# A change to a kernel

A Trainium2 kernel in Tile for eight cores. Each change is traced through the code before it is run; then its result is given, and at the end why.

## The inputs

From the reference program:

~~~python
D_MODEL = 2048
BATCH = 1
SEQ = 512
DEPTH = 1
CHUNK = 64
N_META = 16
SSM_WIDTH = D_MODEL // 2
SSM_GROUP = 16
SSM_GROUPS = SSM_WIDTH // SSM_GROUP
SSM_STATE = 64
SB_WIDTH = D_MODEL // 2
SB_HEADS = 8
SB_HEAD_DIM = SB_WIDTH // SB_HEADS
Q_BLOCK = 128
IN_WIDTH = 2 * SSM_WIDTH + 4 * SB_WIDTH
DEEPNORM_ALPHA = (2.0 * DEPTH) ** 0.25
DEEPNORM_BETA = (8.0 * DEPTH) ** -0.25
LN_EPS = 1e-5
DT_MIN = 1e-3
DT_MAX = 1e-1
kernel_name = "hybrid_s5_stickbreaking_gated_deepnorm"
~~~

The reference program's inputs, by name, type and shape, before any split over the cores:

~~~text
x: bfloat16 [1, 512, 2048]
meta_tokens: bfloat16 [16, 2048]
w_in: bfloat16 [1, 2048, 6144]
ssm_lambda_re: bfloat16 [1, 64, 64]
ssm_lambda_im: bfloat16 [1, 64, 64]
ssm_log_dt: bfloat16 [1, 64]
ssm_b_re: bfloat16 [1, 64, 64, 16]
ssm_b_im: bfloat16 [1, 64, 64, 16]
ssm_c_re: bfloat16 [1, 64, 16, 64]
ssm_c_im: bfloat16 [1, 64, 16, 64]
ssm_d: bfloat16 [1, 64, 16]
w_glu: bfloat16 [1, 1024, 2048]
b_glu: bfloat16 [1, 2048]
w_branch_ssm: bfloat16 [1, 1024, 2048]
w_branch_sb: bfloat16 [1, 1024, 2048]
w_gate: bfloat16 [1, 2048, 4096]
b_gate: bfloat16 [1, 4096]
w_out: bfloat16 [1, 2048, 2048]
ln_gain: bfloat16 [1, 2048]
ln_bias: bfloat16 [1, 2048]
~~~

## The kernel

This version passes the check below.

~~~python
import math
import concourse.bass as bass
from concourse import mybir
BF = mybir.dt.bfloat16
F32 = mybir.dt.float32
AF = mybir.ActivationFunctionType
OP = mybir.AluOpType
ALL = ("core_a", "core_b", "hbm")
ALPHA = 2.0 ** 0.25
EPS = 1e-5
TWO_PI = 2.0 * math.pi
C1 = 6.28125
C2 = TWO_PI - C1
MAGIC = 12582912.0
PI_SAFE = 3.1415925
NCH = 65
def input_shard_spec():
    return {
        "x": (None, None, ALL),
        "meta_tokens": (None, ALL),
        "ssm_lambda_re": (None, ALL, None),
        "ssm_lambda_im": (None, ALL, None),
        "ssm_log_dt": (None, ALL),
        "ssm_b_re": (None, ALL, None, None),
        "ssm_b_im": (None, ALL, None, None),
        "ssm_c_re": (None, ALL, None, None),
        "ssm_c_im": (None, ALL, None, None),
        "ssm_d": (None, ALL, None),
        "w_branch_ssm": (None, None, ALL),
        "w_branch_sb": (None, None, ALL),
        "w_out": (None, None, ALL),
        "ln_gain": (None, ALL),
        "ln_bias": (None, ALL),
    }
def kernel(tc, ins, outs):
    nc = tc.nc
    x = ins["x"]
    out = outs[0]
    w_in = ins["w_in"]
    V, S, G, PE, SP = nc.vector, nc.scalar, nc.gpsimd, nc.tensor, nc.sync
    groups = [list(range(8))]
    with (
        tc.sbuf_pool(name="wt", bufs=1) as wt,
        tc.sbuf_pool(name="ac", bufs=1) as ac,
        tc.sbuf_pool(name="tm", bufs=2) as tm,
        tc.psum_pool(name="mm", bufs=3) as mm,
        tc.psum_pool(name="aux", bufs=3) as aux,
        tc.psum_pool(name="px", bufs=1) as px,
    ):
        z_all = ac.tile([128, 8, 512], BF, name="z_all")
        s_all = ac.tile([128, 8, 512], BF, name="s_all")
        o_all = ac.tile([128, 8, 512], BF, name="o_all")
        xT = ac.tile([128, 8, 2, 528], BF, name="xT")
        xpiece = [(c, a, b) for c in range(2) for a, b in ((16, 272), (272, 528))]
        shared = [z_all, s_all, o_all]
        cc_guard = tc.collective(replica_groups=groups, shared_outs=[t[:] for t in [*shared, xT]], sems=len(shared) + 5)
        cc = cc_guard.__enter__()
        if True:
            sem_of = {id(t): s for t, s in zip(shared, cc.sems)}
            def allgather(dst, src):
                s = sem_of[id(dst)]
                inc = cc.remote_dma_broadcast_einops(dst[:], src, remote_sem=s, repeat="R p f -> S p R f")
                cc.wait_inc(s, inc, acquire=[dst[:]])
            xc = ac.tile([128, 4, 256], BF, name="xc")
            xv = x[0].rearrange("(t p) d -> p t d", p=128)
            S.dma_start(out=xc[:, 0:2, :], in_=xv[:, 0:2, :])
            SP.dma_start(out=xc[:, 2:4, :], in_=xv[:, 2:4, :])
            pid = nc.partition_id()
            ms = tc.manual_schedule(engines={mybir.EngineType.DVE, mybir.EngineType.Pool, mybir.EngineType.PE, mybir.EngineType.Activation, mybir.EngineType.SP})
            ms.__enter__()
            pp_guard = tc.sbuf_pool(name="pp", bufs=1)
            pp = pp_guard.__enter__()
            zero = ac.tile([128, 528], BF, name="zero")
            V.memset(zero[:], 0.0)
            ident = ac.tile([128, 128], BF, name="ident")
            G.memset(ident[:], 0.0)
            G.affine_select(
                out=ident[:], in_=ident[:], compare_op=OP.not_equal, fill=1.0, base=0, pattern=[[-1, 128]],
                channel_multiplier=1,
            )
            swp = ac.tile([128, 128], BF, name="swp")
            V.tensor_copy(swp[:, 0:64], ident[:, 64:128])
            V.tensor_copy(swp[:, 64:128], ident[:, 0:64])
            sgn = ac.tile([128, 1], F32, name="sgn")
            V.memset(sgn[0:64], 1.0)
            V.memset(sgn[64:128], -1.0)
            blk = ac.tile([128, 8, 16], BF, name="blk")
            G.memset(blk[:], 1.0)
            G.affine_select(
                out=blk[:], in_=blk[:], compare_op=OP.is_ge, fill=0.0, base=0, pattern=[[-16, 8], [0, 16]],
                channel_multiplier=1,
            )
            G.affine_select(
                out=blk[:], in_=blk[:], compare_op=OP.is_ge, fill=0.0, base=15, pattern=[[16, 8], [0, 16]],
                channel_multiplier=-1,
            )
            emask = [ac.tile([128, 1], F32, name=f"emask{e}") for e in range(2)]
            for e in range(2):
                V.tensor_reduce(
                    out=emask[e][:], in_=blk[:].rearrange("p (q e) c -> p q e c", e=2)[:, :, e, 0:1],
                    axis=mybir.AxisListType.XY, op=OP.max,
                )
            nio = ac.tile([128, NCH], F32, name="nio")
            G.iota(nio[:], pattern=[[1, NCH]], base=0, channel_multiplier=0, allow_small_or_imprecise_dtypes=True)
            mt_sb = ac.tile([16, 256], BF, name="mt_sb")
            w6 = [(pp if i in (0, 2, 3) else wt).tile([128, 16, 128], BF, name=f"w6_{i}") for i in range(6)]
            def load_w6(i, c):
                SP.dma_start(
                    out=w6[i][:].rearrange("p (r c) n -> p r c n", c=2)[:, :, c, :],
                    in_=w_in[0, :, bass.ds(pid * 128 + i * 1024, 128)].rearrange(
                        "(r c p) n -> p r c n", p=128, c=2
                    )[:, :, c, :],
                )
            nat = pp.tile([16, 128], BF, name="nat")
            natb = pp.tile([7, 128], BF, name="natb")
            ldt = ac.tile([128, 8], BF, name="ldt")
            bs1 = pp.tile([128, 8, 16], BF, name="bs1")
            cn1 = pp.tile([128, 128], BF, name="cn1")
            cn2 = pp.tile([128, 128], BF, name="cn2")
            br = ins["ssm_b_re"][0].rearrange("g p c -> p g c")
            bi = ins["ssm_b_im"][0].rearrange("g p c -> p g c")
            cr = ins["ssm_c_re"][0].rearrange("g c p -> (g c) p")
            ci = ins["ssm_c_im"][0].rearrange("g c p -> (g c) p")
            wg = wt.tile([128, 16, 2, 256], BF, name="wg")
            def load_wg(i, c):
                SP.dma_start(
                    out=wg[:].rearrange("p (r c) i n -> p r c i n", c=2)[:, :, c, i, :],
                    in_=ins["w_gate"][0, :, bass.ds(pid * 256 + i * 2048, 256)].rearrange(
                        "(r c p) n -> p r c n", p=128, c=2
                    )[:, :, c, :],
                )
            S.dma_start(out=nat[0:8, 0:64], in_=ins["ssm_lambda_re"][0])
            S.dma_start(out=nat[8:16, 0:64], in_=ins["ssm_lambda_im"][0])
            S.dma_start(out=ldt[:], in_=ins["ssm_log_dt"][0].partition_broadcast(128))
            S.dma_start(out=mt_sb[:], in_=ins["meta_tokens"][:, :])
            load_w6(0, 0)
            SP.dma_start(out=bs1[0:64], in_=br)
            SP.dma_start(out=bs1[64:128], in_=bi)
            SP.dma_start(out=cn1[:, 0:64], in_=cr)
            SP.dma_start(out=cn1[:, 64:128], in_=ci)
            load_wg(0, 0)
            load_w6(0, 1)
            SP.dma_start(
                out=natb[0:2, :],
                in_=ins["b_glu"].rearrange("o (i c) -> (o i) c", i=2)[:, bass.ds(pid * 128, 128)],
            )
            for i in range(2):
                SP.dma_start(
                    out=natb[2 + 2 * i : 4 + 2 * i, :],
                    in_=ins["b_gate"][0, bass.ds(pid * 256 + i * 2048, 256)].rearrange("(h p) -> h p", p=128),
                )
            SP.dma_start(out=natb[6:7, :], in_=ins["ssm_d"].rearrange("o g c -> o (g c)"))
            load_wg(0, 1)
            for i in (2, 3, 4, 5, 1):
                load_w6(i, 0)
                load_w6(i, 1)
            wl = wt.tile([128, 8, 2, 128], BF, name="wl")
            for i in range(2):
                SP.dma_start(
                    out=wl[:, :, i, :],
                    in_=ins["w_glu"][0, :, bass.ds(pid * 128 + i * 1024, 128)].rearrange("(k p) c -> p k c", p=128),
                )
            load_wg(1, 0)
            load_wg(1, 1)
            wbb = wt.tile([128, 8, 256], BF, name="wbb")
            SP.dma_start(out=wbb[:], in_=ins["w_branch_sb"][0].rearrange("(k p) c -> p k c", p=128))
            wbs = wt.tile([128, 8, 256], BF, name="wbs")
            SP.dma_start(out=wbs[:], in_=ins["w_branch_ssm"][0].rearrange("(k p) c -> p k c", p=128))
            wo = wt.tile([128, 16, 256], BF, name="wo")
            SP.dma_start(out=wo[:], in_=ins["w_out"][0].rearrange("(k p) c -> p k c", p=128))
            gain = ac.tile([128, 256], BF, name="gain")
            SP.dma_start(out=gain[:], in_=ins["ln_gain"][0].partition_broadcast(128))
            beta = ac.tile([128, 256], BF, name="beta")
            SP.dma_start(out=beta[:], in_=ins["ln_bias"][0].partition_broadcast(128))
            mine = ac.tile([128, 2, 528], BF, name="mine")
            warm = aux.tile([128, 512], F32, name="aux", tag="aux")
            def warm_up(n):
                for _ in range(n):
                    PE.matmul(warm[:], lhsT=zero[:, 0:128], rhs=zero[:, 0:512], start=True, stop=True)
            pu = mm.tile([128, 512], F32, name="mm", tag="mm")
            pm = px.tile([128, 3, 16], F32, name="pm")
            WT = [ac.tile([128, 8, 128], BF, name=f"WT{e}") for e in range(2)]
            CP = ac.tile([128, 8, 8, 32], BF, name="CP")
            MT = ac.tile([128, 8, 128], BF, name="MT")
            COS = ac.tile([128, 8, NCH], F32, name="COS")
            SSIN = ac.tile([128, 8, NCH], F32, name="SSIN")
            RD = ac.tile([128, 8, NCH], F32, name="RD")
            W = pp.tile([128, 8, 128], BF, name="W")
            X1b = pp.tile([128, 128], BF, name="X1b")
            CW = pp.tile([128, 8, 128], BF, name="CW")
            par = ac.tile([128, 16], F32, name="par")
            bia = ac.tile([128, 7], F32, name="bia")
            hbias = ac.tile([128, 5], F32, name="hbias")
            def small(name, n=8):
                return ac.tile([128, n], F32, name=name)
            ra = pp.tile([128, 8, NCH], F32, name="ra")
            ka = pp.tile([128, 8, NCH], F32, name="ka")
            hpi = ac.tile([128, 1], F32, name="hpi")
            V.memset(hpi[:], math.pi / 2)
            def prep():
                pt = aux.tile([128, 24], BF, name="aux", tag="aux")
                PE.transpose(pt[:, 0:16], nat[:], ident[0:16, 0:16])
                V.tensor_copy(par[:], pt[:, 0:16])
                LR, LI = par[:, 0:8], par[:, 8:16]
                DT = small("DT")
                S.activation(DT[:], ldt[:], AF.Exp)
                yield
                xl = small("xl")
                th = small("th")
                V.tensor_tensor(th[:], LI, DT[:], OP.mult)
                V.tensor_tensor(xl[:], LR, DT[:], OP.mult)
                mag = small("mag")
                S.activation(mag[:], xl[:], AF.Exp)
                r8 = small("r8")
                S.activation(r8[:], xl[:], AF.Exp, scale=8.0)
                kt = small("kt")
                rth = small("rth")
                den = small("den")
                t8 = small("t8")
                V.tensor_scalar(kt[:], th[:], 1.0 / TWO_PI, MAGIC, OP.mult, OP.add)
                V.tensor_tensor(den[:], LR, LR, OP.mult)
                V.tensor_scalar(kt[:], kt[:], -MAGIC, None, OP.add)
                V.tensor_tensor(t8[:], LI, LI, OP.mult)
                V.scalar_tensor_tensor(rth[:], kt[:], -C1, th[:], OP.mult, OP.add)
                V.tensor_tensor(den[:], den[:], t8[:], OP.add)
                V.scalar_tensor_tensor(rth[:], kt[:], -C2, rth[:], OP.mult, OP.add)
                V.reciprocal(den[:], den[:])
                V.tensor_scalar(rth[:], rth[:], PI_SAFE, -PI_SAFE, OP.min, OP.max)
                V.scalar_tensor_tensor(kt[:], rth[:], -1.0, rth[:], OP.mult, OP.max)
                yield
                sn = small("sn")
                cs = small("cs")
                S.activation(cs[:], kt[:], AF.Sin, scale=-1.0, bias=hpi[:])
                S.activation(sn[:], rth[:], AF.Sin)
                pbs = aux.tile([128, 8, 16], F32, name="aux", tag="aux")
                PE.matmul(pbs[:], lhsT=swp[:], rhs=bs1[:], start=True, stop=True)
                p8 = small("p8")
                k8 = small("k8")
                PR = ac.tile([128, 9, 8], F32, name="PR")
                PI = ac.tile([128, 9, 8], F32, name="PI")
                V.tensor_scalar(k8[:], rth[:], 8.0 / TWO_PI, MAGIC, OP.mult, OP.add)
                V.memset(PR[:, 0, :], 1.0)
                V.memset(PI[:, 0, :], 0.0)
                V.tensor_scalar(k8[:], k8[:], -MAGIC, None, OP.add)
                bs2 = pp.tile([128, 8, 16], F32, name="bs2")
                V.tensor_scalar(bs2[:], pbs[:], sgn[:], -1.0, OP.mult, OP.mult)
                V.scalar_tensor_tensor(p8[:], rth[:], 8.0 / TWO_PI, k8[:], OP.mult, OP.subtract)
                G.tensor_tensor(
                    ra[:], p8[:].unsqueeze(2).to_broadcast([128, 8, NCH]),
                    nio[:].unsqueeze(1).to_broadcast([128, 8, NCH]), OP.mult,
                )
                G.tensor_scalar(ka[:], ra[:], MAGIC, None, OP.add)
                G.tensor_scalar(ka[:], ka[:], -MAGIC, None, OP.add)
                G.tensor_tensor(ra[:], ra[:], ka[:], OP.subtract)
                S.activation(SSIN[0:64], ra[0:64], AF.Sin, scale=2.0 * PI_SAFE)
                S.activation(SSIN[64:128], ra[64:128], AF.Sin, scale=-2.0 * PI_SAFE)
                S.activation(ka[:], ra[:], AF.Abs)
                S.activation(COS[:], ka[:], AF.Sin, scale=-TWO_PI, bias=hpi[:])
                V.tensor_copy(cn2[:, 0:64], cn1[:, 64:128])
                V.tensor_copy(cn2[:, 64:128], cn1[:, 0:64])
                yield
                V.tensor_tensor(PR[:, 1, :], mag[:], cs[:], OP.mult)
                V.tensor_tensor(PI[:, 1, :], mag[:], sn[:], OP.mult)
                nr = small("nr")
                fr = small("fr")
                fi = small("fi")
                w4 = ac.tile([128, 4, 8], F32, name="w4")
                ft = [
                    lambda: V.tensor_scalar(nr[:], PR[:, 1, :], -1.0, None, OP.add),
                    lambda: V.tensor_tensor(w4[:, 0, :], PI[:, 1, :], LI, OP.mult),
                    lambda: V.tensor_tensor(w4[:, 1, :], PI[:, 1, :], LR, OP.mult),
                    lambda: V.tensor_tensor(w4[:, 2, :], nr[:], LR, OP.mult),
                    lambda: V.tensor_tensor(w4[:, 3, :], nr[:], LI, OP.mult),
                    lambda: V.tensor_tensor(fr[:], w4[:, 2, :], w4[:, 0, :], OP.add),
                    lambda: V.tensor_tensor(fi[:], w4[:, 1, :], w4[:, 3, :], OP.subtract),
                    lambda: V.tensor_tensor(fr[:], fr[:], den[:], OP.mult),
                    lambda: V.tensor_tensor(fi[:], fi[:], den[:], OP.mult),
                ]
                tq = [ac.tile([128, 4, 8], F32, name=f"tq{i}") for i in range(4)]
                for m in (1, 2, 4):
                    br_ = PR[:, m : m + 1, :].to_broadcast([128, m, 8])
                    bi_ = PI[:, m : m + 1, :].to_broadcast([128, m, 8])
                    ar_, ai_ = PR[:, 1 : m + 1, :], PI[:, 1 : m + 1, :]
                    for t_, a_, b_ in ((0, ar_, br_), (1, ai_, bi_), (2, ar_, bi_), (3, ai_, br_)):
                        V.tensor_tensor(tq[t_][:, 0:m, :], a_, b_, OP.mult)
                    for f_ in ft[:2]:
                        f_()
                    V.tensor_tensor(PR[:, m + 1 : 2 * m + 1, :], tq[0][:, 0:m, :], tq[1][:, 0:m, :], OP.subtract)
                    V.tensor_tensor(PI[:, m + 1 : 2 * m + 1, :], tq[2][:, 0:m, :], tq[3][:, 0:m, :], OP.add)
                    for f_ in ft[2:3]:
                        f_()
                    ft = ft[3:]
                X1 = ac.tile([128, 8, 16], F32, name="X1")
                X2 = pp.tile([128, 8, 16], F32, name="X2")
                xt = [pp.tile([128, 8, 16], F32, name=f"xt{i}") for i in range(2)]
                fr_b = fr[:].unsqueeze(2).to_broadcast([128, 8, 16])
                fi_b = fi[:].unsqueeze(2).to_broadcast([128, 8, 16])
                V.tensor_tensor(X1[:], bs1[:], fr_b, OP.mult)
                V.tensor_tensor(xt[0][:], bs2[:], fi_b, OP.mult)
                V.tensor_tensor(X2[:], bs2[:], fr_b, OP.mult)
                V.tensor_tensor(xt[1][:], bs1[:], fi_b, OP.mult)
                V.tensor_tensor(X1[:], X1[:], xt[0][:], OP.add)
                V.tensor_tensor(X2[:], X2[:], xt[1][:], OP.subtract)
                wa = pp.tile([128, 8, 8, 16], F32, name="wa")
                wb = pp.tile([128, 8, 8, 16], F32, name="wb")
                sh4 = [128, 8, 8, 16]
                V.tensor_tensor(
                    wa[:], PR[:, 7::-1, :].unsqueeze(3).to_broadcast(sh4), X1[:].unsqueeze(1).to_broadcast(sh4), OP.mult
                )
                V.tensor_tensor(
                    wb[:], PI[:, 7::-1, :].unsqueeze(3).to_broadcast(sh4), X2[:].unsqueeze(1).to_broadcast(sh4), OP.mult
                )
                V.tensor_tensor(
                    W[:].rearrange("p j (g c) -> p j g c", c=16), wa[:], wb[:], OP.add
                )
                V.tensor_copy(X1b[:], X1[:].rearrange("p g c -> p (g c)"))
                yield
                pc = aux.tile([128, 2, 128], BF, name="aux", tag="aux")
                PE.transpose(pc[:, 0, :], cn1[:], ident[:])
                PE.transpose(pc[:, 1, :], cn2[:], ident[:])
                Y1 = pp.tile([128, 8, 16], F32, name="Y1")
                Y2 = pp.tile([128, 8, 16], F32, name="Y2")
                V.tensor_scalar(Y1[:].rearrange("p g c -> p (g c)"), pc[:, 0, :], sgn[:], None, OP.mult)
                V.tensor_scalar(Y2[:].rearrange("p g c -> p (g c)"), pc[:, 1, :], -1.0, None, OP.mult)
                ca = pp.tile([128, 8, 9, 16], F32, name="ca")
                cb = pp.tile([128, 8, 9, 16], F32, name="cb")
                sh9 = [128, 8, 9, 16]
                G.tensor_tensor(
                    ca[:], PR[:].rearrange("p k g -> p g k").unsqueeze(3).to_broadcast(sh9),
                    Y1[:].unsqueeze(2).to_broadcast(sh9), OP.mult,
                )
                G.tensor_tensor(
                    cb[:], PI[:].rearrange("p k g -> p g k").unsqueeze(3).to_broadcast(sh9),
                    Y2[:].unsqueeze(2).to_broadcast(sh9), OP.mult,
                )
                yield
                V.tensor_copy(RD[:], r8[:].unsqueeze(2).to_broadcast([128, 8, NCH]))
                V.memset(RD[:, :, 0:1], 0.0)
                V.tensor_tensor(
                    CW[:].rearrange("p g (k c) -> p g k c", c=16), ca[:, :, 0:8, :], cb[:, :, 0:8, :], OP.add
                )
                yield
                for e in range(2):
                    G.tensor_tensor(
                        CP[:].rearrange("p (q e) j m -> p q e j m", e=2)[:, :, e, :, 16 * e : 16 * e + 16],
                        ca[:].rearrange("p (q e) k c -> p q e k c", e=2)[:, :, e, 1:9, :],
                        cb[:].rearrange("p (q e) k c -> p q e k c", e=2)[:, :, e, 1:9, :],
                        OP.add,
                    )
            def own_transposed(i):
                c, a, b = xpiece[i]
                pxt = aux.tile([128, 256], BF, name="aux", tag="aux")
                for t in range(2):
                    PE.transpose(
                        pxt[:, t * 128 : 128 + t * 128], xc[:, 2 * (i % 2) + t, c * 128 : (c + 1) * 128], ident[:]
                    )
                return mine[:, c, a:b], pxt[:]
            def send_own(k, dst, src):
                s = cc.sems[len(shared) + k]
                inc = cc.remote_dma_broadcast_einops(dst, src, remote_sem=s, repeat=SEND[len(src.shape)])
                cc.wait_inc(s, inc, acquire=[dst])
            SEND = {2: "R p f -> S p R f", 3: "R p c f -> S p R c f"}
            def send_piece(i):
                c, a, b = xpiece[i]
                send_own(i, xT[:, :, c, a:b], mine[:, c, a:b])
            def partial(p, wslice, c, h, r0=0, r1=8):
                t0, n = (0, 512) if h is None else (256 * h, 256)
                for r in range(r0, r1):
                    PE.matmul(
                        p[:, t0 : t0 + n], lhsT=wslice(2 * r + c), rhs=xT[:, r, c, 16 + t0 : 16 + t0 + n],
                        start=(c == 0 and not h and r == 0), stop=(c == 1 and h != 0 and r == 7),
                        skip_group_check=True,
                    )
            def proj(wslice):
                p = mm.tile([128, 512], F32, name="mm", tag="mm")
                partial(p, wslice, 0, None)
                partial(p, wslice, 1, None)
                return p
            def meta(i, wi):
                for k in range(16):
                    PE.matmul(
                        pm[:, i, :], lhsT=w6[wi][:, k, :], rhs=xT[:, k // 2, k % 2, 0:16], start=k == 0, stop=k == 15
                    )
            u_sb = ac.tile([128, 528], BF, name="u_sb")
            q_sb = ac.tile([128, 512], BF, name="q_sb")
            k_sb = ac.tile([128, 528], BF, name="k_sb")
            gt = [[ac.tile([128, 512], F32, name=f"gt0{h}") for h in range(2)], [None, None]]
            def wu(k):
                return w6[0][:, k, :]
            def wgate(i, h):
                return lambda k: wg[:, k, i, h * 128 : (h + 1) * 128]
            warm_up(5)
            V.tensor_copy(*own_transposed(0))
            V.tensor_copy(*own_transposed(2))
            V.tensor_copy(nat[0:16, 64:128], nat[0:16, 0:64])
            send_piece(0)
            steps = prep()
            next(steps)
            warm_up(2)
            next(steps)
            for i in (1, 3):
                o_, p_ = own_transposed(i)
                S.activation(o_, p_, AF.Copy)
            pmt = aux.tile([128, 2, 16], BF, name="aux", tag="aux")
            for c in range(2):
                PE.transpose(pmt[:, c, :], mt_sb[:, c * 128 : (c + 1) * 128], ident[0:16, 0:16])
            S.activation(mine[:, :, 0:16], pmt[:], AF.Copy)
            for i in (1, 2, 3):
                send_piece(i)
            send_own(4, xT[:, :, :, 0:16], mine[:, :, 0:16])
            next(steps)
            next(steps)
            pg0 = [mm.tile([128, 512], F32, name="mm", tag="mm") for h in range(2)]
            V.memset(CP[:], 0.0)
            for tk in range(2):
                partial(pu, wu, 0, tk)
                for h in range(2):
                    partial(pg0[h], wgate(0, h), 0, tk)
            next(steps)
            ptb = aux.tile([128, 24], BF, name="aux", tag="aux")
            PE.transpose(ptb[:, 0:7], natb[:], ident[0:7, 0:7])
            S.activation(bia[:], ptb[:, 0:7], AF.Copy)
            S.activation(hbias[:], ptb[:, 1:6], AF.Copy, scale=0.5)
            partial(pu, wu, 1, 0)
            partial(pu, wu, 1, 1)
            meta(0, 0)
            S.activation(u_sb[:, 16:528], pu[:], AF.Copy)
            S.activation(u_sb[:, 0:16], pm[:, 0, :], AF.Copy)
            for hf in range(2):
                pw = aux.tile([128, 4, 128], BF, name="aux", tag="aux")
                for j in range(4):
                    PE.transpose(pw[:, j, :], W[:, 4 * hf + j, :], ident[:])
                V.tensor_scalar(WT[0][:, 4 * hf : 4 * hf + 4, :], pw[:], emask[0][:], None, OP.mult)
                S.activation(WT[1][:, 4 * hf : 4 * hf + 4, :], pw[:], AF.Copy, scale=emask[1][:])
            partial(pg0[0], wgate(0, 0), 1, None)
            S.activation(gt[0][0][:], pg0[0][:], AF.Tanh, scale=0.5, bias=hbias[:, 1:2])
            next(steps)
            next(steps, None)
            uv = u_sb[:].rearrange("p (n j) -> p n j", j=8)
            Sb = ac.tile([128, 8, NCH], BF, name="Sb")
            g0 = ac.tile([128, 8, NCH], F32, name="g0")
            g1 = ac.tile([128, 8, NCH], F32, name="g1")
            St = [aux.tile([128, 2, NCH], F32, name="aux", tag="aux") for q in range(3)]
            St.append(mm.tile([128, 2, NCH], F32, name="mm", tag="mm"))
            for e in range(2):
                for j in range(8):
                    for q in range(4):
                        PE.matmul(
                            St[q][:, e, :], lhsT=WT[e][32 * q : 32 * q + 32, j, :],
                            rhs=uv[32 * q : 32 * q + 32, 0:NCH, j], start=j == 0, stop=j == 7,
                        )
            for q in range(4):
                S.activation(Sb[:, 2 * q : 2 * q + 2, :], St[q][:], AF.Copy)
                V.tensor_tensor(g0[:, 2 * q : 2 * q + 2, :], St[q][:], COS[:, 2 * q : 2 * q + 2, :], OP.mult)
            partial(pg0[1], wgate(0, 1), 1, None)
            S.activation(gt[0][1][:], pg0[1][:], AF.Tanh, scale=0.5, bias=hbias[:, 2:3])
            for hf in range(2):
                pr = aux.tile([128, 4, 128], F32, name="aux", tag="aux")
                for g in range(4):
                    PE.matmul(pr[:, g, :], lhsT=X1b[:], rhs=CW[:, 4 * hf + g, :], start=True, stop=True)
                V.tensor_tensor(
                    MT[:].rearrange("p d (g c) -> p d g c", c=16)[:, :, 4 * hf : 4 * hf + 4, :],
                    pr[:].rearrange("p g (d c) -> p d g c", c=16),
                    blk[:, 4 * hf : 4 * hf + 4, :].unsqueeze(1).to_broadcast([128, 8, 4, 16]),
                    OP.mult,
                )
            V.scalar_tensor_tensor(MT[:, 0, :], ident[:], bia[:, 6:7], MT[:, 0, :], OP.mult, OP.add)
            pq = mm.tile([128, 512], F32, name="mm", tag="mm")
            partial(pq, lambda k: w6[2][:, k, :], 0, None)
            for hf in range(2):
                sw = aux.tile([128, 4, NCH], F32, name="aux", tag="aux")
                PE.matmul(sw[:], lhsT=swp[:], rhs=Sb[:, 4 * hf : 4 * hf + 4, :], start=True, stop=True)
                V.tensor_tensor(g1[:, 4 * hf : 4 * hf + 4, :], sw[:], SSIN[:, 4 * hf : 4 * hf + 4, :], OP.mult)
            py = px.tile([128, 64, 8], F32, name="py", tag="py")
            for d in range(8):
                PE.matmul(
                    py[:, :, d:8], lhsT=MT[:, d, :], rhs=uv[:, 2:66, 0 : 8 - d], start=d == 0, stop=False,
                    skip_group_check=True,
                )
            V.tensor_tensor(g0[:], g0[:], g1[:], OP.add)
            flat = "p g n -> p (g n)"
            V.tensor_tensor_scan(
                g1[:].rearrange(flat), RD[:].rearrange(flat), g0[:].rearrange(flat), 0.0, OP.mult, OP.add
            )
            Pt = ac.tile([128, 8, 64], BF, name="Pt")
            Qt = ac.tile([128, 8, 64], BF, name="Qt")
            V.tensor_tensor(Qt[:], g1[:, :, 1:NCH], SSIN[:, :, 1:NCH], OP.mult)
            V.tensor_tensor(Pt[:], g1[:, :, 1:NCH], COS[:, :, 1:NCH], OP.mult)
            partial(pq, lambda k: w6[2][:, k, :], 1, None)
            S.activation(q_sb[:], pq[:], AF.Copy)
            pk = mm.tile([128, 512], F32, name="mm", tag="mm")
            partial(pk, lambda k: w6[3][:, k, :], 0, None)
            ph = aux.tile([128, 8, 64], F32, name="aux", tag="aux")
            PE.matmul(ph[:], lhsT=swp[:], rhs=Qt[:], start=True, stop=False)
            PE.matmul(ph[:], lhsT=ident[:], rhs=Pt[:], start=False, stop=True)
            Hb = ac.tile([128, 8, 64], BF, name="Hb")
            S.activation(Hb[:], ph[:], AF.Copy)
            partial(pk, lambda k: w6[3][:, k, :], 1, None)
            meta(1, 3)
            S.activation(k_sb[:, 16:528], pk[:], AF.Copy)
            S.activation(k_sb[:, 0:16], pm[:, 1, :], AF.Copy)
            for j in range(8):
                for g in range(8):
                    q = g // 2
                    PE.matmul(
                        py[32 * q : 32 * q + 32, :, j], lhsT=CP[:, g, j, :], rhs=Hb[:, g, :], start=False,
                        stop=(g % 2 == 1), skip_group_check=True, tile_position=(0, 32 * q),
                    )
            z_sb = ac.tile([128, 512], BF, name="z_sb")
            S.activation(z_sb[:], py[:].rearrange("p n j -> p (n j)"), AF.Gelu_apprx_tanh)
            allgather(z_all, z_sb[:])
            pp_guard.__exit__(None, None, None)
            lp_guard = tc.sbuf_pool(name="lp", bufs=1, reuse_waits="tile")
            lp = lp_guard.__enter__()
            pv = proj(lambda k: w6[4][:, k, :])
            meta(2, 4)
            vT = lp.tile([128, 640], BF, name="vT")
            V.memset(vT[:, 528:640], 0.0)
            S.activation(vT[:, 16:528], pv[:], AF.Copy, scale=2.0)
            S.activation(vT[:, 0:16], pm[:, 2, :], AF.Copy, scale=2.0)
            tts = []
            att = lp.tile([128, 1344], F32, name="att")
            a0 = 0
            for i in range(4):
                K = 144 + 128 * i
                tt = att[:, a0 : a0 + K]
                a0 += K
                tts.append(tt)
                for c0 in range(0, K, 264):
                    c1 = min(K, c0 + 264) if K > 400 else K
                    if c0 and K <= 400:
                        break
                    pz = aux.tile([128, 512], F32, name="aux", tag="aux")
                    PE.matmul(
                        pz[:, 0 : c1 - c0], lhsT=q_sb[:, i * 128 : (i + 1) * 128], rhs=k_sb[:, c0:c1],
                        start=True, stop=True,
                    )
                    S.activation(tt[:, c0:c1], pz[:, 0 : c1 - c0], AF.Tanh, scale=0.5 / math.sqrt(128.0))
                G.affine_select(
                    out=tt[:, K - 128 : K], in_=tt[:, K - 128 : K], compare_op=OP.is_gt, fill=-1.0, base=0,
                    pattern=[[-1, 128]], channel_multiplier=1,
                )
            ats = []
            for i in range(4):
                K = 144 + 128 * i
                nb = i + 2
                tt = tts[i]
                V.tensor_scalar(tt[:, 0:K], tt[:, 0:K], -0.5, 0.5, OP.mult, OP.add)
                it = tm.tile([128, 529], F32, name="att_i")
                V.memset(it[:, K : K + 1], 1.0)
                V.tensor_tensor_scan(
                    it[:, 0:K][:, ::-1], tt[:, 0:K][:, ::-1], zero[:, 0:K], 1.0,
                    OP.mult, OP.add,
                )
                at = lp.tile([128, nb * 128], BF, name=f"att_a{i}")
                ats.append(at)
                G.memset(at[:, K : nb * 128], 0.0)
                V.tensor_tensor(at[:, 0:K], it[:, 1 : K + 1], it[:, 0:K], OP.subtract)
            v_sb = lp.tile([128, 5, 128], BF, name="v_sb")
            pvt = aux.tile([128, 5, 128], BF, name="aux", tag="aux")
            for b in range(5):
                PE.transpose(pvt[:, b, :], vT[:, b * 128 : (b + 1) * 128], ident[:])
            S.activation(v_sb[:], pvt[:], AF.Copy)
            pg = proj(lambda k: w6[5][:, k, :])
            tg2 = lp.tile([128, 512], F32, name="tg2", tag="tga")
            S.activation(tg2[:], pg[:], AF.Tanh, scale=0.5)
            sgb = lp.tile([128, 512], F32, name="sgb", tag="tgb")
            V.scalar_tensor_tensor(sgb[:], tg2[:], 1.0, pg[:], OP.add, OP.mult)
            po = px.tile([128, 64, 8], F32, name="po", tag="py")[:].rearrange("p n j -> p (n j)")
            aTs = []
            def transpose_weights(i):
                nb = i + 2
                pat = aux.tile([128, 5, 128], BF, name="aux", tag="aux")
                for b in range(nb):
                    PE.transpose(pat[:, b, :], ats[i][:, b * 128 : (b + 1) * 128], ident[:])
                aT = lp.tile([128, nb, 128], BF, name=f"att_aT{i}")
                S.activation(aT[:], pat[:, 0:nb, :], AF.Copy)
                aTs.append(aT)
            pg1 = mm.tile([128, 512], F32, name="mm", tag="mm")
            for i in range(3):
                transpose_weights(i)
            partial(pg1, lambda k: w6[1][:, k, :], 0, None)
            transpose_weights(3)
            partial(pg1, lambda k: w6[1][:, k, :], 1, None)
            tg1 = lp.tile([128, 512], F32, name="tg1", tag="tga")
            S.activation(tg1[:], pg1[:], AF.Tanh, scale=0.5)
            for i in range(4):
                nb = i + 2
                for b in range(nb):
                    PE.matmul(
                        po[:, i * 128 : (i + 1) * 128], lhsT=v_sb[:, b, :], rhs=aTs[i][:, b, :], start=b == 0,
                        stop=b == nb - 1,
                    )
            ob = lp.tile([128, 512], BF, name="ob")
            V.tensor_tensor(ob[:], po, sgb[:], OP.mult)
            allgather(o_all, ob[:])
            sgs = lp.tile([128, 512], F32, name="sgs")
            V.scalar_tensor_tensor(sgs[:], tg1[:], 1.0, pg1[:], OP.add, OP.mult)
            pb = mm.tile([128, 512], F32, name="mm", tag="mm")
            for r in range(8):
                PE.matmul(pb[:], lhsT=wl[:, r, 1, :], rhs=z_all[:, r, :], start=r == 0, stop=r == 7)
            tB = lp.tile([128, 512], F32, name="tB", tag="tga")
            S.activation(tB[:], pb[:], AF.Tanh, scale=0.5, bias=hbias[:, 0:1])
            V.scalar_tensor_tensor(tB[:], tB[:], 1.0, sgs[:], OP.add, OP.mult)
            pa = mm.tile([128, 512], F32, name="mm", tag="mm")
            for r in range(8):
                PE.matmul(pa[:], lhsT=wl[:, r, 0, :], rhs=z_all[:, r, :], start=r == 0, stop=r == 7)
            s_sb = lp.tile([128, 512], BF, name="s_sb")
            V.scalar_tensor_tensor(s_sb[:], pa[:], bia[:, 0:1], tB[:], OP.add, OP.mult)
            allgather(s_all, s_sb[:])
            for h in range(2):
                gt[1][h] = lp.tile([128, 512], F32, name=f"gt1{h}")
            def gate1(c0, c1):
                for h in range(2):
                    p = mm.tile([128, 512], F32, name="mm", tag="mm")
                    for k in range(16):
                        PE.matmul(
                            p[:, 0 : c1 - c0], lhsT=wgate(1, h)(k), rhs=xT[:, k // 2, k % 2, 16 + c0 : 16 + c1],
                            start=k == 0, stop=k == 15,
                        )
                    S.activation(
                        gt[1][h][:, c0:c1], p[:, 0 : c1 - c0], AF.Tanh, scale=0.5, bias=hbias[:, 3 + h : 4 + h]
                    )
            m2 = [lp.tile([128, 512], F32, name=f"m2_{h}") for h in range(2)]
            def branch_sb(c0, c1):
                for h in range(2):
                    p = mm.tile([128, 512], F32, name="mm", tag="mm")
                    for r in range(8):
                        PE.matmul(
                            p[:, 0 : c1 - c0], lhsT=wbb[:, r, h * 128 : (h + 1) * 128], rhs=o_all[:, r, c0:c1],
                            start=r == 0, stop=r == 7,
                        )
                    V.scalar_tensor_tensor(
                        m2[h][:, c0:c1], gt[1][h][:, c0:c1], 1.0, p[:, 0 : c1 - c0], OP.add, OP.mult
                    )
            pieces = [(128 * t, 128 * t + 128) for t in range(4)]
            mx = [lp.tile([128, 2, c1 - c0], BF, name=f"mx{c0}") for c0, c1 in pieces]
            m_all = [lp.tile([128, 8, 2, c1 - c0], BF, name=f"m_all{c0}") for c0, c1 in pieces]
            st_all = [lp.tile([128, 8, 6], F32, name=f"st_all{i}") for i in range(4)]
            f_all = [lp.tile([128, 8, 256], BF, name=f"f_all{i}") for i in range(4)]
            shared2 = [*m_all, *st_all, *f_all]
            cc_guard.__exit__(None, None, None)
            with tc.collective(replica_groups=groups, shared_outs=[t[:] for t in shared2], sems=len(shared2) + 1) as cc:
                sem_of.update({id(t): s for t, s in zip(shared2, cc.sems)})
                def branch_ssm(i):
                    c0, c1 = pieces[i]
                    n = c1 - c0
                    for h in range(2):
                        p = mm.tile([128, 512], F32, name="mm", tag="mm")
                        for r in range(8):
                            PE.matmul(
                                p[:, 0:n], lhsT=wbs[:, r, h * 128 : (h + 1) * 128], rhs=s_all[:, r, c0:c1],
                                start=r == 0, stop=r == 7,
                            )
                        t_ = tm.tile([128, 256], F32, name="m1")
                        V.scalar_tensor_tensor(t_[:, 0:n], gt[0][h][:, c0:c1], 1.0, p[:, 0:n], OP.add, OP.mult)
                        V.tensor_tensor(mx[i][:, h, :], t_[:, 0:n], m2[h][:, c0:c1], OP.add)
                    s = sem_of[id(m_all[i])]
                    inc = cc.remote_dma_broadcast_einops(
                        m_all[i][:].rearrange("p r h t -> p r (h t)"), mx[i][:].rearrange("p h t -> p (h t)"),
                        remote_sem=s, repeat="R p f -> S p R f",
                    )
                    cc.wait_inc(s, inc, acquire=[m_all[i][:]])
                warm_rs = lp.tile([128, 1], F32, name="warm_rs")
                nhalf = lp.tile([128, 1], F32, name="nhalf")
                V.memset(nhalf[:], -0.5)
                epst = lp.tile([128, 1], F32, name="epst")
                V.memset(epst[:], EPS / (ALPHA * ALPHA))
                hh = att[:, 0:1024].rearrange("p (t c) -> p t c", t=4)
                fin = lp.tile([128, 4, 256], BF, name="fin")
                def finish(t):
                    mv = tm.tile([128, 2], F32, name="mv")
                    V.bn_aggr(mv[:], st_all[t][:].rearrange("p r s -> p (r s)"))
                    rs = tm.tile([128, 1], F32, name="rs")
                    if t:
                        S.activation(rs[:], mv[:, 1:2], AF.Sqrt, bias=epst[:])
                    else:
                        V.tensor_scalar(rs[:], mv[:, 1:2], EPS / (ALPHA * ALPHA), None, OP.add)
                        G.tensor_tensor(rs[:], rs[:], nhalf[:], OP.pow)
                    n_ = tm.tile([128, 256], F32, name="nrm")
                    V.scalar_tensor_tensor(n_[:], hh[:, t, :], mv[:, 0:1], gain[:], OP.subtract, OP.mult)
                    if t:
                        V.reciprocal(rs[:], rs[:])
                    V.scalar_tensor_tensor(fin[:, t, :], n_[:], rs[:], beta[:], OP.mult, OP.add)
                    parts = [(0, 128, SP)] if t < 3 else [(0, 64, SP), (64, 128, S)]
                    for n, (a, b, eng) in enumerate(parts):
                        s = cc.sems[len(shared2)] if n else sem_of[id(f_all[t])]
                        inc = cc.remote_dma_broadcast_einops(
                            f_all[t][a:b], fin[a:b, t, :], remote_sem=s, repeat="R p f -> S p R f"
                        )
                        cc.wait_inc(s, inc, acquire=[f_all[t][a:b]])
                        eng.dma_start(
                            out=out[0, t * 128 + a : t * 128 + b, :],
                            in_=f_all[t][a:b].rearrange("p r c -> p (r c)"),
                        )
                def project(t):
                    i = next(j for j, (c0, c1) in enumerate(pieces) if c0 <= 128 * t < c1)
                    o0 = 128 * t - pieces[i][0]
                    p = mm.tile([128, 512], F32, name="mm", tag="mm")
                    for r in range(8):
                        for h in range(2):
                            PE.matmul(
                                p[:, 0:256], lhsT=m_all[i][:, r, h, o0 : o0 + 128],
                                rhs=wo[:, 2 * r + h, :], start=(r == 0 and h == 0), stop=(r == 7 and h == 1),
                            )
                    V.scalar_tensor_tensor(hh[:, t, :], p[:, 0:256], 0.125 / ALPHA, xc[:, t, :], OP.mult, OP.add)
                    bst = tm.tile([128, 6], F32, name="bst")
                    V.bn_stats(bst[:], hh[:, t, :])
                    allgather(st_all[t], bst[:])
                gate1(0, 256)
                branch_sb(0, 256)
                branch_ssm(0)
                branch_ssm(1)
                gate1(256, 384)
                branch_sb(256, 384)
                project(0)
                branch_ssm(2)
                gate1(384, 512)
                finish(0)
                S.activation(warm_rs[:], epst[:], AF.Sqrt)
                branch_sb(384, 512)
                branch_ssm(3)
                project(1)
                project(2)
                finish(1)
                project(3)
                finish(2)
                finish(3)
                ms.__exit__(None, None, None)
            lp_guard.__exit__(None, None, None)
~~~

## The check

Each version is built for the chip and then run in the instruction-level simulator with its race detector on. The run must end, and the outputs must be finite and agree with the reference within bounds. A version can fail by a data race, a semaphore race, a deadlock, NaN or inf, wrong values, a read of memory that it has not written, or a refusal by the build. The simulator fills memory that was never written with NaN and refuses most reads of bytes that still belong to an earlier tile. Tile gives a tile its slot at its first write; tiles of one tag take their slots in the order in which the code first writes them, while other ready work may be reordered; a deadlock over slots is found when the kernel is built. The race detector takes semaphore waits and drains, with what follows from them, as order. Queue order serves between TensorE's matmuls and transposes, except in the row-tile case below; on another engine it does not order a compute instruction's write after an earlier compute instruction's read, whatever the distance. It also counts as data races, when nothing orders them, two engines on one PSUM bank and 32-partition quadrant, reads included; two matmuls from different row tiles of one tiling mode into one bank and quadrant; and two Pool instructions in which different Q7 cores both read or both write the same 16 partitions, the cores being counted from each operand's start partition. A wait on an engine's compute instruction covers its earlier compute instructions. Most reads of SBUF or PSUM bytes last written under another tensor's name are refused, padding included.

## Change 1, to the kernel above

~~~diff
--- before.py
+++ after.py
@@ -1,6 +1,7 @@
 import math
 import concourse.bass as bass
 from concourse import mybir
+from concourse.replica_groups import CoreAddress, get_dma_mask_from_physical, logical_to_physical_core_id
 BF = mybir.dt.bfloat16
 F32 = mybir.dt.float32
 AF = mybir.ActivationFunctionType
@@ -32,6 +33,12 @@
         "ln_gain": (None, ALL),
         "ln_bias": (None, ALL),
     }
+def route_to_rank0(arm):
+    rank = arm.logical % 8
+    phys = [logical_to_physical_core_id(arm.logical - rank + r, arm.node_id_4) for r in range(8)]
+    masks = [get_dma_mask_from_physical(p, phys[0]) for p in phys]
+    dst = CoreAddress.from_physical(phys[0])
+    return rank, dst.pnc, dst.rid, masks
 def kernel(tc, ins, outs):
     nc = tc.nc
     x = ins["x"]
@@ -639,6 +646,8 @@
             st_all = [lp.tile([128, 8, 6], F32, name=f"st_all{i}") for i in range(4)]
             f_all = [lp.tile([128, 8, 256], BF, name=f"f_all{i}") for i in range(4)]
             shared2 = [*m_all, *st_all, *f_all]
+            for t_ in f_all:
+                V.memset(t_[:], 0.0)
             cc_guard.__exit__(None, None, None)
             with tc.collective(replica_groups=groups, shared_outs=[t[:] for t in shared2], sems=len(shared2) + 1) as cc:
                 sem_of.update({id(t): s for t, s in zip(shared2, cc.sems)})
@@ -682,17 +691,18 @@
                     if t:
                         V.reciprocal(rs[:], rs[:])
                     V.scalar_tensor_tensor(fin[:, t, :], n_[:], rs[:], beta[:], OP.mult, OP.add)
-                    parts = [(0, 128, SP)] if t < 3 else [(0, 64, SP), (64, 128, S)]
-                    for n, (a, b, eng) in enumerate(parts):
-                        s = cc.sems[len(shared2)] if n else sem_of[id(f_all[t])]
-                        inc = cc.remote_dma_broadcast_einops(
-                            f_all[t][a:b], fin[a:b, t, :], remote_sem=s, repeat="R p f -> S p R f"
+                    s = sem_of[id(f_all[t])]
+                    for arm in tc.SwitchCoreId([mybir.EngineType.Pool], n=128):
+                        rank, pnc, rid, masks = route_to_rank0(arm)
+                        cc.remote_dma(
+                            f_all[t][:, rank, :], fin[:, t, :], remote_sem=s, pid=pnc, routing_id=rid,
+                            dma_engine_mask=masks[rank],
                         )
-                        cc.wait_inc(s, inc, acquire=[f_all[t][a:b]])
-                        eng.dma_start(
-                            out=out[0, t * 128 + a : t * 128 + b, :],
-                            in_=f_all[t][a:b].rearrange("p r c -> p (r c)"),
-                        )
+                        if rank == 0:
+                            cc.wait_inc(s, sum(m.bit_count() for m in masks), acquire=[f_all[t][:]])
+                    SP.dma_start(
+                        out=out[0, t * 128 : (t + 1) * 128, :], in_=f_all[t][:].rearrange("p r c -> p (r c)")
+                    )
                 def project(t):
                     i = next(j for j, (c0, c1) in enumerate(pieces) if c0 <= 128 * t < c1)
                     o0 = 128 * t - pieces[i][0]
~~~

### Trace

1. The hunks, in order.
   - An import of `CoreAddress`, `get_dma_mask_from_physical` and `logical_to_physical_core_id`.
   - A helper `route_to_rank0(arm)`: it gives rank (0..7), the address of the group's rank 0, and eight DMA engine masks.
   - `V.memset(t_[:], 0.0)` on the four `f_all` tiles, [128, 8, 256] BF, before the first collective closes.
   - In `finish(t)`: the broadcast of `fin` into every core's `f_all[t]`, the waits on all cores and the split at t = 3 go. A per-core switch on Pool, a `remote_dma` to one core, a wait in the rank 0 arms only, and one SP store of [128, 2048] take their place. `cc.sems[len(shared2)]` is no longer used.

2. The helper's arithmetic. For logical core 0, rank = 0 and `phys` lists cores 0..7. For core 5, rank = 5, and `arm.logical - rank + r` again runs 0..7. For core 127, rank = 7 and the list runs 120..127, with `phys[0]` being core 120. With `groups = [list(range(8))]` every core of a group of eight names the same destination. `masks[rank]` is the sender's own route to rank 0. The indices are consistent.

3. The memsets. Each tile is 8 × 256 × 2 = 4096 bytes per partition and was already allocated in `lp`, so no space is added. The operand is bf16 in SBUF on VectorE, which is legal. Could a remote write land on rank 0 before its own memset and then be zeroed? The memset stands before `with tc.collective(... shared_outs=[t[:] for t in shared2] ...)`, and `f_all` is among those shared outs. The opening of that collective therefore comes after the memset as an access to the same tile, and peers send only inside it. `finish(0)` on any core also follows `V.bn_aggr(mv[:], st_all[t]...)`, which needs rank 0's `bst`, sent inside the collective. That gives a second chain through rank 0. VectorE issues the memset ahead of `bn_stats`, and a wait on an engine's compute instruction covers its earlier compute instructions. The suspicion of a late zero closes.

4. Shapes of the send. `f_all[t][:, rank, :]` is [128, 256] and so is `fin[:, t, :]`. For rank 0 the destination is bytes 0..511 of each row, for rank 3 bytes 1536..2047, for rank 7 bytes 3584..4095. The eight senders write disjoint bytes that together cover 4096, so rank 0's tile is complete. Partition comes from dim 0 on both sides.

5. The semaphore count. Each sender uses `masks[rank]` and raises `s` on rank 0. Rank 0 waits for `sum(m.bit_count() for m in masks)`, all eight routes together. The Trainium skill's page DMA: Bandwidth & Descriptors states that a DMA's engines finish independently and that only the full increment means all data landed. Can the wait be met by a mixture of sends, leaving one short? Each `sem_of[id(f_all[t])]` serves one t, and one send per core reaches it, so the threshold is the total and nothing from t = 1 can fill t = 0. On ranks 1..7 nothing raises their own `s` and nothing waits on it. The count closes, provided a mask bit is one increment, which the rank 0 line presumes.

6. Cycles between cores. On rank 0 Pool may stall at t = 0 until all eight cores have sent. Each peer needs `st_all[0]` for its `fin`, and rank 0 sent that in `project(0)`, before `finish(0)`. `branch_ssm(3)` comes after, and no peer needs `m_all[3]` for its `finish(0)`. At t = 3, `project(3)` precedes `finish(2)`, so all statistics have gone out before the last two stalls. Peers never wait for rank 0's f stage. No cycle appears.

7. Order within a core. `fin[:, t, :]` is written by `V.scalar_tensor_tensor` and read by the Pool-issued send, an ordinary dependency through the tile. The SP store reads `f_all[t]` after the switch. On rank 0 the acquire in the arm names `f_all[t][:]`, so the store follows the wait. Elsewhere the store follows the memset. The removed Activation store of partitions 64..127 is covered by the SP store of all 128. The removed waits served the old writers of `f_all`, which no longer exist on ranks 1..7.

8. What each core stores. The loop `for arm in ...` sends every core's columns to rank 0 only. On rank 0, `out[0, 0:128, :]` receives columns 0..255 from rank 0, 768..1023 from rank 3 and 1792..2047 from rank 7: the full row. On rank 1 no remote write reaches `f_all[0]`. Does anything else fill it there? The only local writer is `V.memset(t_[:], 0.0)`; the send's local operand is `fin`. Not even rank 1's own columns are put in its `f_all`. The SP store stands outside the `if rank == 0`, so rank 1 writes 128 × 2048 zeros, and the same at t = 1, 2 and 3. Ranks 1..7 therefore finish with `out` all zero.

9. Does that matter? `input_shard_spec` shards inputs only, and in the passing code each core stores the complete `out`, which makes it one replicated output per core. Zeros are written bytes, so neither NaN nor an unwritten read arises. Whether the comparison covers every core or only rank 0's copy is not in a printed line. If it covers them all, seven copies differ from a normalised output with gain and bias by far more than rounding.

10. Weighing. Spaces, counts, cycles and local order close. The riskiest new access is the SP read of `f_all[t]`; on rank 0 the line `cc.wait_inc(s, sum(m.bit_count() for m in masks), acquire=[f_all[t][:]])` closes it, while on seven cores it reads zeros on every schedule. The forecast is finite wrong values on those cores, with a pass still quite possible if only rank 0's output is compared.

Verdict before the run: it gives wrong values (chance of passing: 42 in 100).

### Result

The version passed the check.

## Why change 1 passed

A near version read memory that it had not written, or went out of bounds:

~~~text
concourse.bass_interp.WorkerFailure: Worker process crashed during simulation: 3 (exit code 1), 4 (exit code 1), 5 (exit code 1), 6 (exit code 1)
Worker 3 raised RuntimeError: Attempt to read data for sbuf tensor f_all0_992 (id: 140) accessed memory that's uninitialized
(The other workers' errors are in this exception's `raised`, and on stderr.)
~~~

From that version to this one:

~~~diff
--- before.py
+++ after.py
@@ -647,4 +647,6 @@
             f_all = [lp.tile([128, 8, 256], BF, name=f"f_all{i}") for i in range(4)]
             shared2 = [*m_all, *st_all, *f_all]
+            for t_ in f_all:
+                V.memset(t_[:], 0.0)
             cc_guard.__exit__(None, None, None)
             with tc.collective(replica_groups=groups, shared_outs=[t[:] for t in shared2], sems=len(shared2) + 1) as cc:
~~~

The place most likely to break is the SP store of `f_all[t][:]`. It stands after the switch, so all eight cores run it, while the sends fill only rank 0's tile. There, eight slices of 512 bytes make up the full 4096 per partition. On the other seven cores the only writer is `V.memset(t_[:], 0.0)`.

The near version lacks exactly those two lines, and worker 3 stopped on an uninitialized read of `f_all0_992`; this store is the only read of `f_all` in the printed code. With the memset it reads written zeros.

On rank 0 the memset cannot erase arriving data. A peer's `fin` needs rank 0's `bst`, which VectorE makes after the memsets, and a wait on an engine's compute instruction covers its earlier compute instructions.

The store is ordered by a settled rule on arms: a dependent after the join waits for the largest count over the arms, and the join pads the others. The rank 0 arm's `cc.wait_inc(s, sum(m.bit_count() for m in masks), acquire=[f_all[t][:]])` thus holds rank 0's store until all sends land, and no other core hangs.

Ranks 1 to 7 store zeros, yet the run passed. The likely reading is that their copies of `out` do not enter the comparison; no printed line says so. A simulator pass does not settle behaviour on the chip (not run).

The trace in hindsight. Step 9 recognised that no printed line says whose `out` is compared, yet step 10 and the verdict ranked wrong values above a pass. It assumed that seven zero copies would count against the result. The deliberate form of the changed code, every send aimed at rank 0 and a zero fill for the rest, pointed to a single copy that matters; the result agrees with that.

Step 5 is false in "nothing raises their own `s` and nothing waits on it": the join pads `s` in the other arms, and the store after the join waits for the largest total. Step 6 is false in "On rank 0 Pool may stall": `cc.wait_inc` is called without `block_collective=True`, so it executes nothing itself and holds later accesses to the acquired buffer. Its finding of no cycle survives. Step 7 reached the right order for the store on rank 0 but omitted the join, which carries the wait out of the arm. Steps 3, 4 and 8 hold.

To carry over. When a broadcast becomes a send to one core but every core still stores the receive buffer, check who writes that buffer on the non-receiving cores, and keep apart the questions of written bytes, of order after the join and of whose output is compared.
